# A change to a kernel

A Trainium2 kernel in raw Bass. Each change is traced through the code before it is run; then its result is given, and at the end why.

## The inputs

From the reference program:

~~~python
D_MODEL = 1024
BATCH = 1
SEQ = 1024
DEPTH = 1
D_MIX = D_MODEL
D_A = D_MIX // 2
D_B = D_MIX - D_A
CHUNK = 128
H_A = 4
HD_A = D_A // H_A
H_B = 4
HD_B = D_B // H_B
CONV_W = 31
D_FF = 4 * D_MODEL
IN_COLS = 2 * D_A + 2 * D_B
EPS = 1e-6
DEPTH_2 = 2
N_A_LAYERS = DEPTH_2 // 2
N_B_LAYERS = DEPTH_2 - N_A_LAYERS
QB = 128
DA_HEAD_DIM = 64
DA_HEADS = D_MODEL // (2 * DA_HEAD_DIM)
DA_QK = DA_HEADS * 2 * DA_HEAD_DIM
DA_V = DA_HEADS * 2 * DA_HEAD_DIM
DA_IN = 2 * DA_QK + DA_V + DA_V
LAMBDA_INIT = tuple(0.8 - 0.6 * math.exp(-0.3 * l) for l in range(N_A_LAYERS))
SB_HEAD_DIM = 64
SB_HEADS = D_MODEL // SB_HEAD_DIM
SB_W = SB_HEADS * SB_HEAD_DIM
SB_IN = SB_W + SB_W
ROPE_THETA = 500000.0
ROT_DIM = DA_HEAD_DIM // 4
RMS_EPS = 1e-6
_drawn_inputs = setup_inputs
def setup_inputs(seed=0):
    out = dict(first_inputs(seed))
    for name, value in second_inputs(seed + 1).items():
        if name != "x":
            out[name + "_2"] = value
    return out
def setup_inputs(seed=0):
    import zlib
    import numpy as np
    out = dict(_drawn_inputs(seed))
    spreads = {}
    factors = {'sgu_ln_g': 3.856,
     'sgu_ln_b': 8.0,
     'conv_ln_b': 4.939,
     'a_norm_2': 4.021,
     'a_q_norm_2': 8.0,
     'a_k_norm_2': 8.0,
     'a_lq1_2': 7.542,
     'a_lk1_2': 5.4,
     'a_lk2_2': 4.772,
     'a_subln_2': 6.245,
     'kv_norm_2': 7.005,
     'b_norm_2': 7.102}
    for name, (base, spread) in spreads.items():
        noise = np.random.default_rng([zlib.crc32(name.encode()), seed]).standard_normal(out[name].shape)
        drawn = base * np.exp(spread * noise) if base else spread * noise
        out[name] = __import__('jax').numpy.asarray(drawn.astype(out[name].dtype))
    for name, factor in factors.items():
        out[name] = (out[name] * factor).astype(out[name].dtype)
    return out
~~~

## The kernel

This version passes the check below. Parts that the changes do not touch are left out, as marked.

~~~python
import math
from contextlib import ExitStack
import concourse.bass as bass
from concourse import mybir
F32 = mybir.dt.float32
F16 = mybir.dt.float16
BF16 = mybir.dt.bfloat16
I32 = mybir.dt.int32
ALU = mybir.AluOpType
ACT = mybir.ActivationFunctionType
AX = mybir.AxisListType
P = 128
S = 1024
D = 1024
NT = S // P
# ... lines 16 to 31 left out
    def up(self, *key, by=1):
        self.n += by
        self.value[key] = self.n
        return self.sem, by
    def at(self, *key):
        return self.sem, self.value.get(key, 1)
    def last(self):
        return self.sem, self.n
class Nothing:
    def then_inc(self, sem, by):
        return self
class Program:
    def __init__(self, engine=None):
        self.engine, self.passed = engine, {}
    def wait_ge(self, sem, value):
        if sem and self.passed.get(sem.name, 0) < value:
            self.passed[sem.name] = value
            if self.engine:
                self.engine.wait_ge(sem, value)
# ... lines 51 to 56 left out
    def activation(self, *a, **k):
        return self.engine.activation(*a, **k) if self.engine else Nothing()
# ... lines 59 to 62 left out
    def tensor_copy(self, *a):
        return self.engine.tensor_copy(*a) if self.engine else Nothing()
    def tensor_tensor(self, *a):
        return self.engine.tensor_tensor(*a) if self.engine else Nothing()
    def tensor_scalar(self, *a):
        return self.engine.tensor_scalar(*a) if self.engine else Nothing()
    def scalar_tensor_tensor(self, out, in0, scalar, in1, op0, op1):
        if not self.engine:
            return Nothing()
        return self.engine.scalar_tensor_tensor(out=out, in0=in0, scalar=scalar, in1=in1, op0=op0, op1=op1)
# ... lines 73 to 76 left out
    def tensor_reduce(self, *a, **k):
        return self.engine.tensor_reduce(*a, **k) if self.engine else Nothing()
    def reciprocal(self, *a):
        return self.engine.reciprocal(*a) if self.engine else Nothing()
# ... lines 81 to 89 left out
        self.turn, self.place, self.held, self.before, self.emptied = 0, {}, {}, {}, {}
# ... lines 91 to 101 left out
    def ap(self, key):
        return self.aps[self.place.get(key, 0)]
    def empty(self, keys, signal, *mark):
        up = signal.up(*mark)
        for key in keys:
            self.emptied[key] = signal.last()
        return up
# ... lines 109 to 138 left out
def block_kernel(nc, A):
    ctx = ExitStack()
    with ctx:
# ... lines 142 to 144 left out
        def sig(name):
            if name not in signals:
                signals[name] = Signal(ctx.enter_context(nc.semaphore("s_" + name)))
            return signals[name]
# ... lines 149 to 153 left out
        WS = RG[:, 8192:16384]
        ident = sb("ident", [P, P])
        ones = sb("ones", [P, P])
        OV = sb("OV", [P, 2304])
# ... lines 158 to 172 left out
        lamt = sb("lamt", [P, 8])
# ... lines 174 to 176 left out
        mx = sb("mx", [P, 32])
# ... lines 178 to 180 left out
        oss = sb("oss", [P, 16])
# ... lines 182 to 184 left out
        banks = Banks(PS)
# ... lines 186 to 188 left out
        ssc = scl[:, 14:15]
        ksc, zsc, nsc, vsc = (scl[:, 6 + 2 * i:8 + 2 * i] for i in range(4))
        def col(i, n=1):
            return scl[:, i:i + n]
# ... lines 193 to 279 left out
        AT = [OV[:, 0:1024], WS[:, 7168:8192]]
        def ea(u):
            return RG[:, 512 * u:512 * u + 512] if u < 4 else EA[u % 4]
        def e2(u):
            return RG[:, 2048 + 512 * u:2560 + 512 * u] if u < 3 else E2[u % 3]
# ... lines 285 to 306 left out
        da_groups = [(i, range(h, h + n)) for i in range(NT) for n in [(4, 2, 1, 1, 1, 1, 1, 1)[i]]
                     for h in range(0, 8, n)]
        da_first = sum(i < 4 for i, _ in da_groups)
        def da_bank(u, c):
            if u < da_first:
                return 2 * (u % 3) + c
            return 2 * ((da_first + 2 * (u - da_first) + c) % 3)
        def da_width(u):
            i, hs = da_groups[u]
            return len(hs) * 128 * (i + 1)
        def da_scores(u, c):
            b = da_bank(u, c)
# ... lines 319 to 324 stand in the diff
                     for n in [(8, 4, 2, 2, 1, 1, 1, 1)[i]] for h in range(0, 16, n)]
        sb_last = {i: max(u for u, (j, _) in enumerate(sb_groups) if j == i) for i in range(NT)}
        sb_pieces = range(22, 30)
        def piece(a, u):
            at = 512 * (u - sb_pieces[0])
            return a[:, at:at + 512]
        def sb_pitch(i):
            return (128, 256, 512, 512)[i] if i < 4 else 1024
        def sb_scores(u):
            i, hs = sb_groups[u]
            z = PS[:, 1024 * (u % 3):1024 * (u % 3) + len(hs) * sb_pitch(i)]
            return z.rearrange("p (h k) -> p h k", h=len(hs))[:, :, 0:width(i)]
        def by_head(buffer, u):
            i, hs = sb_groups[u]
            return buffer[:, 0:len(hs) * width(i)].rearrange("p (h k) -> p h k", h=len(hs))
        def halves(n):
            return [(s, 512 * s, min(512, n - 512 * s)) for s in range((n + 511) // 512)]
        def sb_halves(u):
            i, hs = sb_groups[u]
            return halves(len(hs) * width(i))
        def width(i):
            return 128 * (i + 1)
# ... lines 347 to 350 left out
        def tensor(e):
# ... lines 352 to 471 left out
            for c in range(3):
                b = banks.take_at(("line", c), (4, 5, 1)[c])
                e.wait_ge(*sig("constants").at("ones"))
# ... lines 475 to 478 left out
            e.wait_ge(*sig("constants").at("sgu_w"))
# ... lines 480 to 489 left out
            for h in range(4):
                for n in range(2):
                    b = banks.take(("sgu", h, n))
                    e.wait_ge(*sig("constants").at("sgu_b"))
# ... lines 494 to 597 left out
            def up(c):
                for z, (mi, n) in enumerate(half_first):
                    if c == 0 and z == 2:
                        spread("norm2", 1)
                    product_t(UP[c], mi, n, h_rhs, ("up", c, mi, n), ready=h_ready("norm2", n),
                              between=(lambda: sums("norm2", 1)) if (c, z) == (0, 1) else None)
# ... lines 604 to 658 left out
            e.wait_ge(*sig("constants").at("identity"))
            e.wait_ge(*sig("bank_dve").at("qt", 31))
            def scores(u):
# ... lines 662 to 667 left out
                for x, h in enumerate(hs):
# ... lines 669 to 680 left out
            def turn_a(v, part):
                if 0 <= v < N and part < len(halves(da_width(v))):
                    s, at, n = halves(da_width(v))[part]
                    b = banks.take_at(("ta", v, s), 6)
                    e.wait_ge(*sig("joined_a").at(v))
                    e.wait_ge(*banks.free(("ta", v, s)))
                    for x in range(0, n, 128):
                        mm = e.transpose(b[:, x:x + 128], ea(v)[:, at + x:at + x + 128], ident[:, :])
                    mm.then_inc(*full.up("ta", v, s))
            N = len(da_groups)
# ... lines 691 to 695 left out
            for u in range(2, N + 3):
                if u == 2:
                    scores(3)
                if 4 <= u < N:
                    scores(u)
                turn_a(u - 2, 0)
                if u == N + 2:
                    for i in range(4):
                        finish_turn(i, 0, i)
                if u >= 3:
                    v = u - 3
                    i, hs = da_groups[v]
                    for x, h in enumerate(hs):
                        if h % 4 == 0:
                            banks.take_at(("pva", i, h // 4), 7)
                            e.wait_ge(*banks.free(("pva", i, h // 4)))
                            e.wait_ge(*sig("bank_act").at("vv", 1, NT - 1))
# ... lines 713 to 719 stand in the diff
                turn_a(u - 2, 1)
                if u == N + 2:
                    for i in range(4):
                        finish_turn(i, 1, (i + 4) % 6)
            for z, (c, n, mi) in enumerate(ao_order):
                if z in (2, 3):
                    for i in (2 * z, 2 * z + 1):
# ... lines 727 to 736 left out
            for c in range(2):
                for z, (mi, n) in enumerate(half_first if c == 0 else tile_first):
# ... lines 739 to 748 left out
            for c in range(2):
                for z, (mi, n) in enumerate(half_first if c == 0 else tile_first):
# ... lines 751 to 765 left out
            e.wait_ge(*sig("constants").at("mask_s"))
# ... lines 767 to 798 left out
            N = len(sb_groups)
# ... lines 800 to 868 left out
        def vector(e):
            full, step = sig("bank_full"), sig("dve_step")
            def measure(i):
                e.wait_ge(*sig("raw1" if i == 1 else "raw").at(i))
                e.tensor_reduce(w_col(i, 0), w_raw(i), AX.X, ALU.max,
                                apply_absolute_value=True).then_inc(*sig("w_peak").up(i))
# ... lines 875 to 904 left out
            def first_factor():
# ... lines 906 to 911 left out
                e.reciprocal(w_col(0, 2), w_inv(0)).then_inc(*sig("w_factor").up(0))
# ... lines 913 to 928 left out
            def scale(i, inv, j=0):
# ... lines 930 to 934 left out
            def inverse(name, n):
                e.wait_ge(*sig("root").at(name, n))
                e.reciprocal(rs[:, 4 * n:4 * n + 4], st[:, 4 * n:4 * n + 4]).then_inc(*step.up())
# ... lines 938 to 944 left out
            def normalize(name, n, X, raw, ks=range(8)):
                e.wait_ge(*full.at("spread", name, n))
                b = banks.ap(("spread", name, n))
                for k in ks:
# ... lines 949 to 951 left out
                    e.scalar_tensor_tensor(raw(k), X[:, k, cols512(n)], gain(name, k), b, ALU.mult, ALU.mult).then_inc(*up)
# ... lines 953 to 960 left out
            def residual(X, k, n, key, i, j=0):
# ... lines 962 to 964 left out
                e.scalar_tensor_tensor(x, banks.ap(key), w_scale(i, j), x, ALU.mult,
                                       ALU.add).then_inc(*banks.empty([key], sig("bank_dve"), *key))
# ... lines 967 to 970 left out
            e.memset(ones[:, :], 1.0).then_inc(*sig("constants").up("ones"))
            e.memset(epst[:, :], EPS).then_inc(*sig("constants").up("eps"))
# ... lines 973 to 982 left out
            e.reciprocal(rs[:, 0:4], st[:, 0:4]).then_inc(*step.up())
# ... lines 984 to 991 left out
            def tokens_scale():
                e.wait_ge(*sig("x_root").at(1))
                e.reciprocal(rs[:, 4:8], st[:, 4:8]).then_inc(*step.up())
# ... lines 995 to 1034 left out
            def run_taps(k):
                for m, w in taps_order[taken[0]:taken[0] + k]:
                    first = turned_taps if m == 3 else 0
                    if w == first + 1:
                        e.wait_ge(*sig("glu").at(m, 1))
                        e.tensor_scalar(MIX[:, 4 + m, :], G[:, m, first:first + S], tap(first, m), gain("conv_b", m),
                                        ALU.mult, ALU.add).then_inc(*sig("conv_dve").up(m, first))
# ... lines 1042 to 1067 left out
            e.tensor_copy(maskb[:, :], mq_t).then_inc(*sig("constants").up("mask_q"))
# ... lines 1069 to 1105 left out
            e.tensor_scalar(subln, LB0[:, 384:512], 1.0 - LAM0, None, ALU.mult).then_inc(*sig("constants").up("subln"))
# ... lines 1107 to 1121 left out
                e.tensor_tensor(ssc, scl[:, 6:7], scl[:, 7:8], ALU.mult).then_inc(*sig("constants").up("ssc"))
# ... lines 1123 to 1146 left out
            e.reciprocal(rs[:, 16:24], st[:, 16:24]).then_inc(*step.up())
            for t in range(NT):
                e.wait_ge(*sig("v_gain").at(t))
                e.wait_ge(*step.last())
                e.scalar_tensor_tensor(V[:, t, :], V[:, t, :], rs[:, 16 + t:17 + t], lnb, ALU.mult,
                                       ALU.add).then_inc(*sig("v_norm").up(t))
# ... lines 1153 to 1163 left out
            e.tensor_copy(identb[:, :], ident[:, :]).then_inc(*sig("constants").up("identity"))
            run_taps(1)
            e.wait_ge(*sig("gated_sum").at(3, 1))
            e.tensor_reduce(col(86), gated_sums, AX.X, ALU.max).then_inc(*sig("gated_peak").up())
# ... lines 1168 to 1178 left out
            def centre_factor(mi):
                c = 24 + 8 * mi
                e.wait_ge(*sig("bank_act").at("csum", mi))
                e.reciprocal(rs[:, c:c + 8], st[:, c:c + 8]).then_inc(*step.up())
# ... lines 1183 to 1210 left out
            def out_residual(part, n, c, mi):
# ... lines 1212 to 1214 left out
                e.scalar_tensor_tensor(x, banks.ap(key), col(31 + c) if part else w_scale(4 + c), x, ALU.mult,
                                       ALU.add).then_inc(*banks.empty([key], sig("bank_dve"), *key))
# ... lines 1217 to 1265 left out
            def up(c):
                for z in range(8):
                    if c == 0 and z == 1:
                        inverse("norm2", 1)
                        diagonal(("norm2", 0), ("norm2", 1), 4)
                    if c == 0 and z in (2, 3):
                        normalize("norm2", 1, XT, lambda k: SQ2n[:, k, :], range(4 * z - 8, 4 * z - 4))
                    feed(UP[c], z + 1)
                    if z == 0:
                        h_scale(UP[c], "norm2")
                    for y in range(z + 1) if c == 0 and z == 3 else [z] if c or z > 3 else []:
                        ff_square(c, y)
                e.wait_ge(*sig("ff_square").last())
                e.tensor_reduce(col(112 + c % 2), col(96 + 8 * (c % 2), 8), AX.X,
                                ALU.max).then_inc(*sig("ff_peak").up(c))
# ... lines 1281 to 1293 left out
            def final_factors(n):
                c = 4 * n
                e.wait_ge(*sig("final_root").at(n))
                e.reciprocal(rs[:, c:c + 4], st[:, c:c + 4]).then_inc(*step.up())
# ... lines 1298 to 1303 left out
                e.reciprocal(rs[:, 8 + c:12 + c], st[:, 8 + c:12 + c]).then_inc(*step.up())
# ... lines 1305 to 1341 left out
            def qk_norm(u):
# ... lines 1343 to 1350 left out
                e.tensor_reduce(oss[:, 0:8], g3(sqb), AX.X, ALU.add).then_inc(*sig("qk_sum").up(u))
# ... lines 1352 to 1359 left out
                e.reciprocal(orr[:, 8:16], orr[:, 0:8]).then_inc(*step.up())
# ... lines 1361 to 1395 left out
            def gate_peak(t):
                e.wait_ge(*sig("gg_gain").at(t))
                e.tensor_reduce(col(32 + t), GG[:, t, :], AX.X, ALU.max, apply_absolute_value=True).then_inc(*step.up())
# ... lines 1399 to 1420 left out
            def finish_mean(bt4):
                l1, m = l_sum(0, 4 * bt4, 0, 32), oss2[:, 32 * bt4:32 * bt4 + 32]
                e.wait_ge(*sig("exp").at(da_first - 1 if bt4 == 0 else len(da_groups) - 1, 1))
# ... lines 1424 to 1426 left out
                e.scalar_tensor_tensor(m, l1, EPS * P, m, ALU.mult, ALU.add).then_inc(*sig("o_mean").up(bt4))
            def finish_root(bt4):
# ... lines 1429 to 1431 left out
                e.reciprocal(rs[:, 32:64], st[:, 32:64]).then_inc(*sig("o_rs").up(bt4))
            def finish_factor():
                e.wait_ge(*sig("o_top").at())
# ... lines 1435 to 1443 left out
            def top(u, sides):
                n, w = len(da_groups[u][1]), width(da_groups[u][0])
                c, m = sides[0], da_scale(u, sides[0])
                if len(sides) == 2:
                    b = 512 * da_bank(u, 0)
                    z = PS[:, b:b + 1024].rearrange("p (c k) -> p c k", c=2)[:, :, 0:n * w]
                    z = z.rearrange("p c (h k) -> p c h k", h=n)
                    m = mx[:, m:m + 2 * n]
                    out = m.rearrange("p (c h) -> p c h", c=2)
                else:
# ... lines 1454 to 1460 stand in the diff
                    top(u, (0, 1))
                elif u < N:
                    top(u, (0,))
                    top(u, (1,))
# ... lines 1465 to 1483 stand in the diff
                    gg = GG[:, i, cols512(g)]
                    c0 = 8 * i + 4 * g
                    e.wait_ge(*full.at("pva", i, hs[-1]))
                    e.wait_ge(*sig("gg_gain").at(i))
                    e.wait_ge(*sig("o_square").at(i, g))
                    e.tensor_tensor(gg, banks.ap(("pva", i, g)), gg, ALU.mult).then_inc(
                        *banks.empty([("pva", i, g)], sig("o_out"), i, g))
                    e.tensor_reduce(oss2[:, c0:c0 + 4], sqb.rearrange("p (h e) -> p h e", h=4), AX.X,
                                    ALU.add).then_inc(*sig("o_sum").up(i, g))
                if da_first <= u < da_first + 8:
                    j = u - da_first
                    e.wait_ge(*sig("raw").at(31))
                    e.tensor_reduce(col(112 + j), w_raw(31)[:, 512 * j:512 * j + 512], AX.X, ALU.max,
                                    apply_absolute_value=True).then_inc(*step.up())
                if u == da_first + 8:
                    e.wait_ge(*step.last())
                    e.tensor_reduce(w_col(31, 0), col(112, 8), AX.X, ALU.max).then_inc(*sig("w_peak").up(31))
                if da_first + 9 <= u < da_first + 13:
                    t, g = NT - 2 + (u - da_first - 9) // 2, (u - da_first - 9) % 2
                    e.wait_ge(*sig("gg_gain").at(t))
                    e.tensor_reduce(col(29 + u - da_first), GG[:, t, cols512(g)], AX.X, ALU.max,
                                    apply_absolute_value=True).then_inc(*step.up())
                if u == da_first + 13:
                    e.wait_ge(*step.last())
                    e.tensor_reduce(col(123), col(32, 10), AX.X, ALU.max).then_inc(*sig("o_peak").up())
                if u == da_first + 5:
                    finish_mean(0)
                if u == da_first + 16:
                    finish_factor()
                if u == da_first + 11:
                    factor(31)
                if u == N:
                    finish_root(0)
                    for x in range(8):
                        finish_half(x % 4, x // 4)
                    for x in range(8):
                        finish_low(x % 4, x // 4)
            finish_mean(1)
            finish_root(1)
            for i in (4, 5, 6):
                finish_tile(i)
            for z, (c, n, mi) in enumerate(ao_order):
                if z in (2, 3):
                    for i in (2 * z, 2 * z + 1):
                        finish_low(i, 0)
# ... lines 1529 to 1534 left out
                if z % 8 == 0:
                    scale(30 + c, col(61))
# ... lines 1537 to 1542 left out
            for c in range(2):
                for z, (mi, n) in enumerate(half_first if c == 0 else tile_first):
# ... lines 1545 to 1581 left out
            e.tensor_copy(maskb[:, :], OV[:, 2048:2176]).then_inc(*sig("constants").up("mask_s"))
# ... lines 1583 to 1592 left out
            N = len(sb_groups)
# ... lines 1594 to 1638 left out
            for c in range(2):
                for t in range(NT):
# ... lines 1641 to 1649 left out
                    if (t, c) == (NT - 1, 1):
                        for x in range(2):
# ... lines 1652 to 1654 left out
                            e.scalar_tensor_tensor(h, banks.ap(key)[:, 0:256], cc, h, ALU.mult,
                                                   ALU.add).then_inc(*banks.empty([key], sig("bank_dve"), *key))
                    else:
                        e.wait_ge(*full.at("fo", t, c))
                        e.scalar_tensor_tensor(o, banks.ap(("fo", t, c)), cc, o, ALU.mult, ALU.add).then_inc(
# ... lines 1660 to 1664 left out
        def scalar(e):
            full = sig("bank_full")
            def convert(i):
# ... lines 1668 to 1671 left out
                if i == 31:
                    e.wait_ge(*full.at("pva", NT - 1, 7))
                    e.wait_ge(*sig("joined_a").at(len(da_groups) - 1))
# ... lines 1675 to 1677 left out
                e.activation(w_slot(i)[:, 0:4096], w_raw(i), ACT.Copy, scale=w_col(i, 2)).then_inc(*sig("w_high").up(i))
# ... lines 1679 to 1681 left out
            def square(name, n, k, X, ready):
                e.wait_ge(*ready)
                for j in range(2 if name == "final" else 1):
# ... lines 1685 to 1687 left out
                    e.activation(squares_at(name, n, k, j), X[:, k, cols512(n)], ACT.Square, scale=scale_).then_inc(
                        *sig("square").up(name, n, k, j))
            def root(name, n):
                e.wait_ge(*full.at("sums", name, n))
                e.wait_ge(*sig("constants").at("eps"))
                e.activation(st[:, 4 * n:4 * n + 4], banks.ap(("sums", name, n))[:, 0:4], ACT.Sqrt, bias=epst[:, 0:1],
                             scale=1.0 / D).then_inc(*banks.empty([("sums", name, n)], sig("root"), name, n))
# ... lines 1695 to 1700 left out
            def bank_high_act(key):
                e.wait_ge(*full.at(*key))
                e.activation(bank_high(key), banks.ap(key), ACT.Copy, scale=2.0 ** -20).then_inc(
# ... lines 1704 to 1715 left out
            e.wait_ge(*sig("constants").at("eps"))
# ... lines 1717 to 1721 left out
            def tokens_root(n):
                for t in range(4 * n, 4 * n + 4):
# ... lines 1724 to 1726 left out
                    e.activation(XS[:, t % 4, :], X0[:, t, :], ACT.Square, accum_out=mx[:, t:t + 1]).then_inc(
                        *sig("x_square").up(t))
                e.wait_ge(*sig("constants").at("eps"))
                e.wait_ge(*sig("x_square").at(4 * n + 3))
                e.activation(st[:, 4 * n:4 * n + 4], mx[:, 4 * n:4 * n + 4], ACT.Sqrt, bias=epst[:, 0:1],
                             scale=1.0 / D).then_inc(*sig("x_root").up(n))
            def tokens_high(n, ks=range(8)):
                for k in ks:
# ... lines 1735 to 1737 left out
                    e.activation(HT[:, 4 * n:4 * n + 4, k // 4, 0, k % 4, :], tokens4(banks.ap(key)), ACT.Copy,
                                 scale=gain("norm1", k)).then_inc(*sig("ht_high").up(n, k))
# ... lines 1740 to 1744 left out
            def first_high(q):
                e.wait_ge(*sig("w_factor").at(0))
                a = 1024 * q
                e.activation(w_slot(0)[:, a:a + 1024], w_raw(0)[:, a:a + 1024], ACT.Copy, scale=w_col(0, 2)).then_inc(
# ... lines 1749 to 1760 left out
            def gate(m, n):
# ... lines 1762 to 1765 left out
                e.activation(sgt[n], banks.ap(("gate", m, n)), ACT.Sigmoid, scale=w_scale(1)).then_inc(
# ... lines 1767 to 1777 left out
            e.activation(lamt[:, 2:4], lamt[:, 0:2], ACT.Exp).then_inc(*sig("lambda_exp").up())
            for t in range(NT):
                e.wait_ge(*full.at("v", t))
                e.wait_ge(*sig("w_scale").at(2, 0))
                if t == 0:
                    e.wait_ge(*sig("lambda_sums").at())
                    e.wait_ge(*sig("constants").at("sgu_b"))
                e.activation(V[:, t, :], banks.ap(("v", t)), ACT.Gelu, scale=w_scale(2)).then_inc(
# ... lines 1786 to 1793 left out
            for j, (mi, n) in enumerate(tile_first):
# ... lines 1795 to 1799 left out
                e.activation(MIX[:, mi, cols512(n)], banks.ap(("u", mi, n)), ACT.Gelu, scale=w_scale(3)).then_inc(
# ... lines 1801 to 1805 left out
            for w in range(turned_taps):
                e.activation(tap_diagonals[:, w, :], cent, ACT.Copy, scale=taps[:, 4 * w + 3:4 * w + 4]).then_inc(
# ... lines 1808 to 1813 left out
            def gated_highs(n):
                e.wait_ge(*sig("gated_factor").at())
                e.wait_ge(*full.at("sgu", 3, 1))
                for k in (0, 2):
                    e.activation(MH[0][:, 0, k:k + 2, cols512(n)], MIX[:, k:k + 2, cols512(n)], ACT.Copy,
                                 scale=col(92)).then_inc(*sig("gated_high").up(n, k))
# ... lines 1820 to 1826 left out
            def centre_root(mi):
                c = 24 + 8 * mi
                e.wait_ge(*full.at("csum", mi))
                e.activation(st[:, c:c + 8], banks.ap(("csum", mi))[:, 0:8], ACT.Sqrt, bias=epst[:, 0:1],
                             scale=1.0 / P).then_inc(*banks.empty([("csum", mi)], sig("bank_act"), "csum", mi))
            def mix_silu(mi, ns=range(2)):
                for n in ns:
                    m = MIX[:, 4 + mi, cols512(n)]
                    e.wait_ge(*sig("bank_dve").at("spread", "mix", n, mi))
                    e.activation(m, m, ACT.Silu, bias=gain("conv_ln_b", mi), scale=gain("conv_ln_g", mi)).then_inc(
                        *sig("silu").up(n, mi))
            def mix_high(mi, ns=range(2)):
                for n in ns:
# ... lines 1840 to 1842 left out
                    e.activation(MH[1][:, 0, mi, cols512(n)], MIX[:, 4 + mi, cols512(n)], ACT.Copy,
                                 scale=col(30)).then_inc(*sig("mix_high").up(n, mi))
# ... lines 1845 to 1872 left out
            def ff_relu(c, z):
# ... lines 1874 to 1881 left out
                e.activation(FT[:, mi, cols512(n)], banks.ap(key), ACT.Relu, scale=w_scale(UP[c])).then_inc(
                    *banks.empty([key], sig("bank_act"), *key))
            def up(c):
                for z in range(8):
                    if c == 0 and z == 1:
                        root("norm2", 1)
                    if c == 0 and z in (2, 3):
                        normalize("norm2", 1, lambda k: SQ2n[:, k, :], range(4 * z - 8, 4 * z - 4))
                    feed(UP[c], z + 1)
                    for y in range(z + 1) if c == 0 and z == 3 else [z] if c or z > 3 else []:
                        ff_relu(c, y)
                    if c == 0 and z == 4:
                        total(7)
            def split_f(c):
                e.wait_ge(*sig("ff_factor").at(c))
                e.wait_ge(*(full.at("down", c - 2, 7, 1) if c > 1 else full.at("out", 1, 1, 1, 3)))
                for n in range(2):
                    e.activation(FH[c % 2][:, 0, :, cols512(n)], FT[:, :, cols512(n)], ACT.Copy,
                                 scale=col(114 + c % 2)).then_inc(*sig("f_high").up(c, n))
            def final_roots(n):
                c = 4 * n
                e.wait_ge(*full.at("sums", "final", n))
                e.activation(st[:, c:c + 4], banks.ap(("sums", "final", n))[:, 0:4], ACT.Sqrt, bias=epst[:, 0:1],
                             scale=1.0 / D).then_inc(*sig("final_root").up(n))
                e.wait_ge(*sig("bank_dve").at("final", n))
                e.activation(st[:, 8 + c:12 + c], st[:, 16 + c:20 + c], ACT.Sqrt, bias=epst[:, 0:1],
                             scale=1.0 / D).then_inc(*sig("final_root2").up(n))
# ... lines 1909 to 1938 left out
            def qk_square(u):
# ... lines 1940 to 1945 left out
                e.activation(sqb, banks.ap(key), ACT.Square, scale=w_scale(i)).then_inc(*sig("qk_square").up(u))
                e.wait_ge(*sig("qk_sum").at(u))
                e.activation(orr[:, 0:8], oss[:, 0:8], ACT.Sqrt, bias=epst[:, 0:1], scale=1.0 / 64).then_inc(
# ... lines 1949 to 1973 left out
            for c in range(2):
                for t in range(NT):
# ... lines 1976 to 1981 left out
                    e.activation(VV[:, t, cols512(c)], banks.ap(("vv", c, t)), ACT.Copy, scale=w_scale(26 + c)).then_inc(
                        *banks.empty([("vv", c, t)], sig("bank_act"), "vv", c, t))
            def gate_silu(t):
                for c in range(2):
# ... lines 1986 to 1988 left out
                    e.activation(GG[:, t, cols512(c)], banks.ap(key), ACT.Silu, scale=w_scale(28 + c)).then_inc(
# ... lines 1990 to 1994 left out
            e.activation(lamt[:, 7:8], epst[:, 0:1], ACT.Exp).then_inc(*sig("table").up())
            def finish_high(i, g):
# ... lines 1997 to 1999 left out
                e.activation(HT[:, i, g, 0, :, :], banks.ap(key).rearrange("p (k q) -> p k q", k=4),
                             ACT.Copy, scale=col(125)).then_inc(*sig("o_high").up(i, g))
            def finish_root(bt4):
# ... lines 2003 to 2005 left out
                e.activation(st[:, 32:64], oss2[:, 32 * bt4:32 * bt4 + 32], ACT.Sqrt, scale=1.0 / P).then_inc(*sig("o_root").up(bt4))
            def turned(v, part):
                if 0 <= v < N and part < len(halves(da_width(v))):
                    s, at, n = halves(da_width(v))[part]
                    e.wait_ge(*full.at("ta", v, s))
                    if v >= 2:
                        i, hs = da_groups[v - 2]
                        e.wait_ge(*full.at("pva", i, hs[-1]))
                    e.copy(AT[v % 2][:, at:at + n], banks.ap(("ta", v, s))[:, 0:n]).then_inc(
                        *banks.empty([("ta", v, s)], sig("turned_a"), v, s))
            def exp(u, c):
                i, hs = da_groups[u]
                w = width(i)
                out = ea(u) if c == 0 else e2(u)
                e.wait_ge(*sig("top_a").at(u, c) if u >= da_first else sig("top_a").at(u, 1))
                if c == 0 and u >= 4:
                    e.wait_ge(*full.at("ta", u - 4, halves(da_width(u - 4))[-1][0]))
# ... lines 2023 to 2034 stand in the diff
                                      bias=mx[:, j:j + 1], scale=ssc, accum_out=l_sum(c, i, h))
                ex.then_inc(*banks.empty(held, sig("exp"), u, c))
            N = len(da_groups)
            for u in range(N + 4):
                if u == 0:
                    e.wait_ge(*sig("weight").at(30))
                if u < N:
# ... lines 2042 to 2048 stand in the diff
                    bo = banks.ap(("pva", i, g))
                    e.wait_ge(*full.at("pva", i, hs[-1]))
                    if (i, g) != (0, 0):
                        e.wait_ge(*(sig("o_sum").at(i, 0) if g else sig("o_sum").at(i - 1, 1)))
                    e.activation(sqb, bo, ACT.Square).then_inc(*sig("o_square").up(i, g))
                if u < N:
                    exp(u, 1)
                if u == 2:
                    gate_silu(NT - 1)
                    e.wait_ge(*sig("table").at())
                    e.activation(lamt[:, 7:8], epst[:, 0:1], ACT.Exp)
                    turned(0, 0)
                if u >= 2:
                    turned(u - 1, 0)
                for x in {N + 1: range(4), N + 2: range(4, 8)}.get(u, ()):
# ... lines 2064 to 2066 left out
            for z, (c, n, mi) in enumerate(ao_order):
# ... lines 2068 to 2078 left out
            for c in range(2):
                for z, (mi, n) in enumerate(half_first if c == 0 else tile_first):
# ... lines 2081 to 2089 left out
            for t in range(NT):
                for c in range(2):
# ... lines 2092 to 2096 left out
                    e.activation(V2[:, t, cols512(c)], banks.ap(("v2", c, t)), ACT.Copy, scale=w_scale(34 + c)).then_inc(
# ... lines 2098 to 2112 left out
            def gate_silu(t):
                for c in range(2):
# ... lines 2115 to 2117 left out
                    e.activation(GG[:, t, cols512(c)], banks.ap(key), ACT.Silu, scale=w_scale(38 + c)).then_inc(
# ... lines 2119 to 2121 left out
            def gate_high(i):
                e.wait_ge(*sig("g_factor").at(i))
                e.wait_ge(*full.at("gt", i, 1))
                for g in range(2):
                    key = ("gt", i, g)
                    e.activation(HT[:, i, g, 0, :, :], banks.ap(key).rearrange("p (k q) -> p k q", k=4),
                                 ACT.Copy, scale=col(40 + i)).then_inc(*sig("g_high").up(i, g))
            def turned(v, part):
                if 0 <= v < N and part < len(sb_halves(v)):
                    s, at, n = sb_halves(v)[part]
                    e.wait_ge(*full.at("tb", v, s))
                    if v >= 2:
                        i, hs = sb_groups[v - 2]
                        e.wait_ge(*full.at("pvb", i, hs[-1]))
                    e.copy(AT2[v % 2][:, at:at + n], banks.ap(("tb", v, s))[:, 0:n]).then_inc(
                        *banks.empty([("tb", v, s)], sig("turned_b"), v, s))
# ... lines 2138 to 2141 left out
            N = len(sb_groups)
            for u in range(N + 4):
                if u < N:
# ... lines 2145 to 2150 left out
                    e.activation(by_head(kept(u), u), sb_scores(u), ACT.Sigmoid, scale=nsc[:, g:g + 1]).then_inc(
# ... lines 2152 to 2158 left out
                if u < N:
# ... lines 2160 to 2163 left out
                    e.activation(by_head(EB[u % 4], u), sb_scores(u), ACT.Sigmoid, scale=zsc[:, g:g + 1]).then_inc(
                        *banks.empty(held, sig("beta"), u))
                if u == 2:
                    for c in range(2):
# ... lines 2168 to 2170 left out
                        e.activation(GG[:, NT - 1, cols512(c)], banks.ap(key), ACT.Sigmoid, scale=w_scale(38 + c)).then_inc(
# ... lines 2172 to 2178 left out
                if u in sb_pieces:
                    e.wait_ge(*sig("w_factor").at(40))
                    e.wait_ge(*full.at(*last_product.get(39, ())))
                    e.activation(piece(w_slot(40), u), piece(w_raw(40), u), ACT.Copy, scale=w_col(40, 2)).then_inc(
# ... lines 2183 to 2194 left out
        def gpsimd(e):
            def across(top, peak):
                return e.partition_all_reduce(top, peak, P, bass.bass_isa.ReduceOp.max)
            def measure(i):
                if i in BOUNDED:
                    return
                e.wait_ge(*sig("w_peak").at(i))
                across(w_col(i, 1), w_col(i, 0)).then_inc(*sig("w_top").up(i))
            def total(i):
                e.wait_ge(*sig("w_sum").at(i))
                across(w_col(i, 1), w_col(i, 0)).then_inc(*sig("w_top").up(i))
# ... lines 2206 to 2208 left out
            def add_square(name, n, k):
                for j in range(2 if name == "final" else 1):
# ... lines 2211 to 2213 left out
                    if k:
                        acc = squares_at(name, n, 0, j)
                        e.tensor_tensor(acc, acc, squares_at(name, n, k, j), ALU.add).then_inc(
                            *sig("square_sum_0" if j == 0 and name == "final" else "square_sum").up(name, n, k))
            e.wait_ge(*sig("gain_peak").at())
            across(scl[:, 12:18], scl[:, 6:12]).then_inc(*sig("gain_top").up("norms"))
            across(scl[:, 26:28], scl[:, 24:26]).then_inc(*sig("gain_top").up("conv"))
            e.wait_ge(*sig("w_peak").at(0))
            across(col(78, 2), col(72, 2)).then_inc(*sig("w_top").up(0))
# ... lines 2223 to 2225 left out
            across(col(90), col(86)).then_inc(*sig("gated_top").up())
# ... lines 2227 to 2231 left out
            def up(c):
                for z in range(8):
                    feed(UP[c], z + 1)
                e.wait_ge(*sig("ff_peak").at(c))
                across(col(121 + c % 2), col(112 + c % 2)).then_inc(*sig("ff_top").up(c))
            up(0)
            up(1)
            for c in range(2, 8):
                for j, key in enumerate(ff_middle[c]):
                    feed(DOWN[c - 2], j + 1)
                up(c)
            for j, key in enumerate(ff_end[0]):
                feed(DOWN[6], j + 1)
            for j, key in enumerate(ff_end[1]):
                feed(DOWN[7], j + 1)
                add_square("final", 0, j)
            for j, key in enumerate(ff_end[2]):
# ... lines 2249 to 2252 left out
            for u, (which, c, t) in enumerate(qk_units):
# ... lines 2254 to 2264 left out
                e.tensor_tensor(r3(1)[:, :, 8:16], g3(q)[:, :, 0:8], sn, ALU.mult).then_inc(*sig("pool_step").up())
                e.wait_ge(*sig("pool_step").last())
                e.tensor_tensor(g3(q)[:, :, 0:16], r3(0), r3(1), ALU.add).then_inc(*sig("rotated").up(u))
# ... lines 2268 to 2271 left out
            e.wait_ge(*sig("constants").at("subln"))
            for t in range(NT):
                gg = GG[:, t, :].rearrange("p (h e) -> p h e", h=8)
                e.wait_ge(*sig("bank_act").at("gg", t, 1))
                e.tensor_tensor(gg, gg, subln.rearrange("p (o e) -> p o e", o=1).broadcast_to([P, 8, P]),
                                ALU.mult).then_inc(*sig("gg_gain").up(t))
            def finish_tile(i):
                r3 = rs[:, 32 + 8 * (i % 4):40 + 8 * (i % 4)].rearrange("p (h o) -> p h o", o=1).broadcast_to([P, 8, P])
                o3 = GG[:, i, :].rearrange("p (h e) -> p h e", h=8)
# ... lines 2281 to 2289 stand in the diff
                feed(30 + c, z % 8 + 1)
            for c in range(2):
                for z in range(8):
                    feed(32 + c, z + 1)
            for t in range(NT):
                for c in range(2):
                    feed(34 + c, t + 1)
# ... lines 2297 to 2299 left out
            measure(40)
            for i in range(NT):
                e.wait_ge(*sig("g_peak").at(i))
                across(col(32 + i), col(24 + i)).then_inc(*sig("g_top").up(i))
            measure(41)
        def sync(e):
            def load(i):
# ... lines 2307 to 2309 left out
                if i == 31:
                    e.wait_ge(*sig("bank_full").at("ta", 3, 0))
                    e.wait_ge(*sig("joined_a").at(2))
# ... lines 2313 to 2337 left out
            e.wait_ge(*sig("bank_full").at("za", len(da_groups) - 1, 1))
# ... lines 2339 to 2362 left out
        for program in (tensor, vector, scalar, gpsimd, sync):
# ... lines 2364 to 2387 left out
def constants():
# ... lines 2389 to 2391 left out
    row, col = i[:, None], i[None, :]
# ... lines 2393 to 2420 left out
~~~

## The check

Each version is built for the chip and then run in the instruction-level simulator with its race detector on. The run must end, and the outputs must be finite and agree with the reference within bounds. A version can fail by a data race, a semaphore race, a deadlock, NaN or inf, wrong values, a read of memory that it has not written, or a refusal by the build. The simulator fills memory that was never written with NaN and refuses most reads of bytes that still belong to an earlier tile.

## Change 1, to the kernel above

~~~diff
--- before.py
+++ after.py
@@ -319,6 +319,8 @@
             return PS[:, 512 * b:512 * b + da_width(u)]
         def da_scale(u, c, x=0):
             return 8 * (u % 4) + c * len(da_groups[u][1]) + x
+        def da_ratio(v, j, n):
+            return oss[:, 8 * (v % 2) + 4 * j:8 * (v % 2) + 4 * j + n]
         def l_sum(c, i, h, n=1):
             return ls[:, 64 * c + 8 * i + h:64 * c + 8 * i + h + n]
         sb_groups = [(i, [*range(h, h + n, 2), *range(h + 1, h + n, 2)]) for i in range(NT)
@@ -713,7 +715,7 @@
                         bo = banks.ap(("pva", i, h // 4))
                         for j in range(i + 1):
                             at = width(i) * x + 128 * j
-                            e.wait_ge(*sig("turned_a").at(v, at // 512))
+                            e.wait_ge(*(sig("turned_late").at(v) if at // 512 else sig("turned_a").at(v, 0)))
                             mm = e.matmul(bo[:, 128 * (h % 4):128 * (h % 4) + 128], AT[v % 2][:, at:at + 128],
                                           VV[:, j, 128 * h:128 * h + 128], start=(j == 0), stop=(j == i))
                     mm.then_inc(*full.up("pva", i, hs[-1]))
@@ -1454,7 +1456,18 @@
                     z, m = da_scores(u, c), mx[:, m:m + 1]
                     out = m
                 e.wait_ge(*full.at("za", u, sides[-1]))
-                e.tensor_reduce(out, z, AX.X, ALU.max, negate=True).then_inc(*sig("top_a").up(u, sides[-1]))
+                e.tensor_reduce(out, z, AX.X, ALU.max, negate=True).then_inc(*step.up())
+                e.wait_ge(*step.last())
+                e.tensor_scalar(m, m, ssc, None, ALU.mult).then_inc(*sig("top_a").up(u, sides[-1]))
+            def turned_late(v):
+                if 0 <= v < N and len(halves(da_width(v))) == 2:
+                    s, at, n = halves(da_width(v))[1]
+                    e.wait_ge(*full.at("ta", v, s))
+                    if v >= 2:
+                        i, hs = da_groups[v - 2]
+                        e.wait_ge(*full.at("pva", i, hs[-1]))
+                    e.tensor_copy(AT[v % 2][:, at:at + n], banks.ap(("ta", v, s))[:, 0:n]).then_inc(
+                        *banks.empty([("ta", v, s)], sig("turned_late"), v))
             N = len(da_groups)
             for u in range(N + 4):
                 if u < da_first:
@@ -1465,19 +1478,15 @@
                 if 1 <= u < N + 1:
                     v = u - 1
                     i, hs = da_groups[v]
-                    w, n = width(i), len(hs)
-                    a, a2 = ea(v), e2(v)
-                    ri, ro = oss[:, 8 * (v % 2):8 * (v % 2) + n], oss[:, 8 * (v % 2) + 4:8 * (v % 2) + 4 + n]
+                    n = len(hs)
                     e.wait_ge(*sig("exp").at(v, 1))
-                    e.reciprocal(ri, l_sum(1, i, hs[0], n)).then_inc(*step.up())
+                    if v >= 2:
+                        e.wait_ge(*sig("joined_a").at(v - 2))
+                    e.reciprocal(da_ratio(v, 0, n), l_sum(1, i, hs[0], n)).then_inc(*step.up())
                     e.wait_ge(*step.last())
-                    e.scalar_tensor_tensor(ro, l_sum(0, i, hs[0], n), lamt[:, 5:6], ri, ALU.mult,
-                                           ALU.mult).then_inc(*step.up())
-                    e.wait_ge(*step.last())
-                    for x in range(n):
-                        ax = a[:, w * x:w * x + w]
-                        join = e.scalar_tensor_tensor(ax, a2[:, w * x:w * x + w], ro[:, x:x + 1], ax, ALU.mult, ALU.add)
-                    join.then_inc(*sig("joined_a").up(v))
+                    e.scalar_tensor_tensor(da_ratio(v, 1, n), l_sum(0, i, hs[0], n), lamt[:, 5:6], da_ratio(v, 0, n),
+                                           ALU.mult, ALU.mult).then_inc(*sig("ratio").up(v))
+                turned_late(u - 2)
                 if 3 <= u < N + 3 and da_groups[u - 3][1][-1] % 4 == 3:
                     i, hs = da_groups[u - 3]
                     g = hs[-1] // 4
@@ -2023,12 +2032,7 @@
                 if c == 1 and u >= 3:
                     e.wait_ge(*sig("joined_a").at(u - 3))
                 held = [("za", u, c, q) for q in range(0, da_width(u), 512)]
-                if c == 0 or u >= da_first:
-                    m = da_scale(u, c)
-                    m = mx[:, m:m + len(hs) * (1 if u >= da_first else 2)]
-                    e.wait_ge(*sig("constants").at("ssc"))
-                    e.activation(m, m, ACT.Copy, scale=ssc).then_inc(*sig("top_scaled").up(u, c))
-                    e.wait_ge(*sig("top_scaled").at(u, c))
+                e.wait_ge(*sig("constants").at("ssc"))
                 for x, h in enumerate(hs):
                     j = da_scale(u, c, x)
                     ex = e.activation(out[:, w * x:w * x + w], da_scores(u, c)[:, w * x:w * x + w], ACT.Exp,
@@ -2042,7 +2046,6 @@
                     exp(u, 0)
                 if u == N:
                     finish_root(0)
-                turned(u - 2, 1)
                 if 3 <= u < N + 3 and da_groups[u - 3][1][-1] % 4 == 3:
                     i, hs = da_groups[u - 3]
                     g = hs[-1] // 4
@@ -2281,9 +2284,23 @@
                 e.wait_ge(*sig("o_rs").at(i // 4))
                 e.wait_ge(*sig("o_out").at(i, 1))
                 e.tensor_tensor(o3, o3, r3, ALU.mult).then_inc(*sig("o_gated_pool").up(i))
-            measure(31)
-            e.wait_ge(*sig("o_peak").at())
-            across(col(124), col(123)).then_inc(*sig("o_top").up())
+            def join(v):
+                i, hs = da_groups[v]
+                w = width(i)
+                e.wait_ge(*sig("ratio").at(v))
+                e.wait_ge(*sig("exp").at(v, 1))
+                for x, h in enumerate(hs):
+                    a = ea(v)[:, w * x:w * x + w]
+                    last = e.scalar_tensor_tensor(a, e2(v)[:, w * x:w * x + w], da_ratio(v, 1, len(hs))[:, x:x + 1], a,
+                                                  ALU.mult, ALU.add)
+                last.then_inc(*sig("joined_a").up(v))
+            for v in range(len(da_groups)):
+                join(v)
+                if v == da_first + 8:
+                    measure(31)
+                if v == da_first + 13:
+                    e.wait_ge(*sig("o_peak").at())
+                    across(col(124), col(123)).then_inc(*sig("o_top").up())
             finish_tile(7)
             for z, (c, n, mi) in enumerate(ao_order):
                 add_square("kv_norm_2", n, 4 * c + mi)
~~~

### Trace

1. Hunks in order.
- `da_ratio(v, j, n)`: names `oss` columns 8*(v%2)+4*j, the same columns as the old `ri`/`ro`.
- PE, PV loop: the wait for a second half changes from `turned_a` to a new semaphore `turned_late`.
- Vector `top`: the reduce now signals `step`. A new `tensor_scalar` multiplies `mx` by `ssc` and signals `top_a`.
- Vector `turned_late(v)`: a new copy from PSUM bank 6 to `AT[v % 2]`, signalling `turned_late`.
- Vector loop: the join is removed, the ratios stay, there is a new `joined_a(v-2)` wait and a new semaphore `ratio`, and `turned_late(u - 2)` is called.
- ACT `exp`: the in-place scaling of `mx` is gone. The ACT call `turned(u - 2, 1)` is gone.
- Pool: `join(v)` for every v, with `measure(31)` and the `o_top` reduction threaded in between.

2. Sizes. `da_groups` takes n = (4,2,1,1,1,1,1,1) over 8 heads, giving 2+4+8+8 = 22 groups for i < 4 and 8 groups for each of i = 4..7. So `da_first` = 22 and N = 54. `da_width` is at most 512 below u = 22 (512, 512, 384, 512) and 640, 768, 896 or 1024 from u = 22 on. A second half therefore exists for v = 22..53 only, and `turned_late` does nothing below that.

3. Scaling in `top`. With two sides `m` is `mx[:, m:m+2n]`; with one side it is `mx[:, m:m+1]`, so `tensor_scalar(m, m, ssc, None, ALU.mult)` covers exactly the columns just reduced. The Trainium skill's VectorE page says that the pipeline DRAIN does not make a same-engine read after write safe. The added `e.wait_ge(*step.last())` sits between the two, which answers that. Is `ssc` ready? Vector wrote it and signalled `constants`. PE waits for the later `constants` mark `"identity"` before any score, and `top` waits for `za`, so the order arrives through PE.

4. Readers of `mx`. `exp` uses `bias=mx[:, j:j + 1]` after waiting for `top_a`, now raised by the scaled write. For u < 22 the wait is `top_a.at(u, 1)`, and `sides[-1]` is 1 there. The slot u % 4 is rewritten only after `za` of u, whose banks were emptied by earlier `exp` calls, as with the old reduce. Sound.

5. Ratios across engines. Slot v % 2 of `oss` is read by Pool's `join(v-2)`. Vector waits `joined_a.at(v - 2)` before overwriting it. `join(v)` waits for `ratio(v)` and `exp(v, 1)`; its columns `da_ratio(v, 1, n)` are the ones written by the instruction that signals `ratio`. `e2(u)` is reused after `joined_a(u-3)`, and `ea(u)` after the `ta(u-4)` transpose. All operands of `join` are in SBUF, so the ban on GpSimd in PSUM is not touched. Core k stays on its own partitions.

6. Semaphore ownership. `joined_a` is now raised by Pool only, `turned_a` by ACT only, `turned_late` and `ratio` by Vector only. `banks.empty([("ta", v, s)], sig("turned_late"), v)` hands bank 6 back, so the next `ta` waits for the right signal. No semaphore gains a second writer.

7. Middle trip, u = 30. Vector: `top(30)`, ratio(29) after `exp(29,1)` and `joined_a(27)`, then `turned_late(28)`. PE trip 30: `scores(30)`, `turn_a(28,0)` after `joined_a(28)` (ratio(28) came in Vector trip 29), PV(27) after `turned_late(27)` (Vector trip 29), then `turn_a(28,1)`, for which ACT frees bank 6 by `turned(28,0)` in trip 29. Vector's `turned_late(28)` then completes. No cycle in the steady state.

8. Pool order. `measure(31)` follows `join(30)`, which needs Vector trip 31; `factor(31)` is in trip 33. `o_top` follows `join(35)`, which needs ratio(35) in trip 36; `finish_factor` is in trip 38. Each need is met before its consumer, so these placements do not block.

9. The tail is the remaining place. Vector trip u = N = 54 does ratio(53) and `turned_late(52)`, then under `if u == N:` runs `finish_root(0)`, eight `finish_half`, and `finish_low(x % 4, x // 4)` for x = 0..7, thus parts 0 and 1 of tiles 0..3. Only trip 55 calls `turned_late(53)`. Question: does anything in trip 54 need `turned_late(53)`?

10. PE trip u = N + 2 = 56 runs `finish_turn(i, 0, i)` first, then PV for v = 53, and only afterwards `finish_turn(i, 1, (i + 4) % 6)`. Group 53 is i = 7, one head, width 1024. For j = 4..7, `at // 512` is 1, so PE waits for `turned_late.at(53)`. Hence the part 1 transposes of tiles 0..3 lie behind `turned_late(53)` on the PE queue.

11. Does `finish_low(i, 1)` need those transposes? Its body is left out. What is printed: ACT's `finish_high(i, g)` writes `HT[:, i, g, 0, :, :]` from `banks.ap(key)`, a transposed bank, and the part index has the same two values. The low part must be the remainder in the same transposed layout, so its source can only be the bank that `finish_turn(i, 1, ...)` fills. Banks 0 and 1, taken again by parts (2,1) and (3,1), are also used by parts (0,0) and (1,0), matching a handback by `finish_low` in this trip. The dependence is an inference, but a tight one.

12. The circle: Vector in trip 54 waits in `finish_low(0, 1)` for PE's `finish_turn(0, 1, 4)`; PE waits in PV(53) for `turned_late(53)`; Vector issues that only in trip 55. Could another engine supply it? No: `turned_late` is raised by Vector alone, and the ACT call is deleted. Before, ACT's `turned(u - 2, 1)` at u = 55 made the second half of 53 without Vector, and `joined_a(53)` came early in Vector trip 54, so PE could reach `finish_turn(i, 1, ...)` while Vector waited. Moving the copy onto Vector closes the loop.

13. Weighing. The scaling, ratio hand-over and Pool joins look ordered. The tail wait does not depend on timing: each queue is in order and the two waits face each other on every schedule. The forecast is a deadlock near the end of the first attention; the remaining doubt is the unprinted body of `finish_low`.

Verdict before the run: it deadlocks (chance of passing: 12 in 100).

### Result

The version was refused by the build.

~~~text
ValueError: I-6823: Engine Pool is invalid for TensorScalarPtr instruction. Must be DVE. A scalar_tensor_tensor runs only on the Vector engine (DVE), and the compiler refuses the program. Use nc.vector.scalar_tensor_tensor
  line 2397, in _: gpsimd(Program(e))
  line 2298, in gpsimd: join(v)
  line 2294, in join: last = e.scalar_tensor_tensor(a, e2(v)[:, w * x:w * x + w], da_ratio(v, 1, len(hs))[:, x:x + 1], a,
  line 72, in scalar_tensor_tensor: return self.engine.scalar_tensor_tensor(out=out, in0=in0, scalar=scalar, in1=in1, op0=op0, op1=op1)
~~~

## Trying a fix

The build refuses `scalar_tensor_tensor` on Pool, as TensorScalarPtr must be DVE. `join`, added by the change, issues it through `Program.scalar_tensor_tensor`; lines 2294 and 2298 name that call and `join(v)`. The join can stay on Pool, where `finish_tile` already uses `tensor_tensor` with a broadcast. Two such instructions supply it: multiply `e2(v)` by the ratio in place, wait through `pool_step`, then add into `ea(v)`. No other printed Pool code uses the refused form. The refusal also hides the circle of step 12: in trip N = 54 Vector likely waits in `finish_low(0, 1)` for PE, which waits for `turned_late(53)`, issued in trip 55. Issuing it in trip 54 opens that circle and keeps the copy on Vector.

~~~diff
--- before.py
+++ after.py
@@ -1487,5 +1487,6 @@
                     e.scalar_tensor_tensor(da_ratio(v, 1, n), l_sum(0, i, hs[0], n), lamt[:, 5:6], da_ratio(v, 0, n),
                                            ALU.mult, ALU.mult).then_inc(*sig("ratio").up(v))
-                turned_late(u - 2)
+                for v in {N: (N - 2, N - 1), N + 1: ()}.get(u, (u - 2,)):
+                    turned_late(v)
                 if 3 <= u < N + 3 and da_groups[u - 3][1][-1] % 4 == 3:
                     i, hs = da_groups[u - 3]
@@ -2290,9 +2291,11 @@
                 e.wait_ge(*sig("ratio").at(v))
                 e.wait_ge(*sig("exp").at(v, 1))
-                for x, h in enumerate(hs):
-                    a = ea(v)[:, w * x:w * x + w]
-                    last = e.scalar_tensor_tensor(a, e2(v)[:, w * x:w * x + w], da_ratio(v, 1, len(hs))[:, x:x + 1], a,
-                                                  ALU.mult, ALU.add)
-                last.then_inc(*sig("joined_a").up(v))
+                n = len(hs)
+                a, a2 = ea(v)[:, 0:n * w], e2(v)[:, 0:n * w]
+                a3 = a2.rearrange("p (h k) -> p h k", h=n)
+                r3 = da_ratio(v, 1, n).rearrange("p (h o) -> p h o", o=1).broadcast_to([P, n, w])
+                e.tensor_tensor(a3, a3, r3, ALU.mult).then_inc(*sig("pool_step").up())
+                e.wait_ge(*sig("pool_step").last())
+                e.tensor_tensor(a, a, a2, ALU.add).then_inc(*sig("joined_a").up(v))
             for v in range(len(da_groups)):
                 join(v)
~~~

In `join` Pool now issues only `tensor_tensor`, and `pool_step` orders the product before the sum. `e2(v)` is free to overwrite, since its next writer waits for `joined_a`. In trip 54 the early `turned_late(53)` needs `ratio(53)`, `turned_late(52)` and ACT's `turned(53, 0)`, none of which lies behind it. Remaining risks are the unprinted finish bodies, the likely fp32 dtype of `E2`, and a reader of shared scratch that relied on joins running on Vector. A pass is more likely than not. Chance of passing: 73 in 100.

The patched version passed the check.

The patched version passed, so the refusal is gone and the build accepts the `tensor_tensor` pair. It was not run on a chip. The pair cures that fault and keeps the join on Pool, giving up the fused instruction. The early `turned_late(N - 1)` was never tested alone: the run shows only that it does no harm. Its need rests on the left-out body of `finish_low`, as the try's "likely" admits.

## Why change 1 failed

The rule comes from the message: a `scalar_tensor_tensor` runs only on the Vector engine, whatever its operands and waits. Before the change the join was issued from `vector(e)`, which kept these lines within that rule.

Splitting it in two makes a read after write on Pool, which the `pool_step` wait orders. The product may overwrite `e2(v)`, because `exp` for side 1 waits for `joined_a` of u - 3 before it refills a slot.

On a chip. The build refuses this version, so no program exists and nothing reaches a chip.

The trace in hindsight. Step 5 went wrong. It closed the moved join with "All operands of `join` are in SBUF, so the ban on GpSimd in PSUM is not touched", testing memory but never whether Pool has the instruction. The printed code gave a clue, not proof: every other printed `scalar_tensor_tensor` call on an engine program stands in `vector(e)`, while Pool's printed elementwise work is `tensor_tensor`.

Steps 9 to 12 inferred a second fault at the tail. No run shows that deadlock: the build stopped first, and the patched version, which issues `turned_late(53)` in trip 54 ahead of the `finish_low` calls, was not tried without that hunk. Its pass agrees with the inference and does not prove it. Step 13 made the deadlock the forecast without weighing a build refusal, which precedes any wait. The counts 22 and 54 and the widths recount correctly.

To carry over. When a change moves an instruction to another engine, check that the engine has that instruction, besides its memory access and its waits; here the message says `scalar_tensor_tensor` runs only on the Vector engine.
